# A change to a kernel

A Trainium2 kernel in raw Bass. Each change is traced through the code before it is run; then its result is given, and at the end why.

## The inputs

From the reference program:

~~~python
D_MODEL = 2048
BATCH = 1
SEQ = 256
DEPTH = 2
N_MIXERS = 2
PLE_DIM = 256
D_FF = ((8 * D_MODEL // 3 + 255) // 256) * 256
EPS = 1e-6
GM_WIDTH = D_MODEL
GM_CHUNK = 128
GM_HEAD_DIM = 128
GM_HEADS = GM_WIDTH // GM_HEAD_DIM
S5_WIDTH = D_MODEL
S5_GROUP = 16
S5_GROUPS = S5_WIDTH // S5_GROUP
S5_STATE = 64
DT_MIN = 1e-3
DT_MAX = 1e-1
N_A = (DEPTH + 1) // 2
N_B = DEPTH // 2
kernel_name = "hybrid_gmlp_s5_interleaved_trunk"
~~~

The reference program's inputs, by name, type and shape:

~~~text
x: float32 [1, 256, 2048]
p: float32 [2, 1, 256, 256]
norm_mix: float32 [2, 2048]
norm_ffn: float32 [2, 2048]
norm_ple: float32 [2, 2048]
norm_final: float32 [2048]
gm_w_in: float32 [1, 2048, 4096]
gm_ln_g: float32 [1, 2048]
gm_ln_b: float32 [1, 2048]
gm_w_s: float32 [1, 16, 128, 128]
gm_b_s: float32 [1, 16, 128]
gm_w_out: float32 [1, 2048, 2048]
s5_w_in: float32 [1, 2048, 2048]
s5_a_re: float32 [1, 128, 64]
s5_a_im: float32 [1, 128, 64]
s5_log_dt: float32 [1, 128]
s5_b_re: float32 [1, 128, 64, 16]
s5_b_im: float32 [1, 128, 64, 16]
s5_c_re: float32 [1, 128, 16, 64]
s5_c_im: float32 [1, 128, 16, 64]
s5_d: float32 [1, 2048]
s5_w_out: float32 [1, 2048, 4096]
ffn_w1: float32 [2, 2048, 5632]
ffn_w3: float32 [2, 2048, 5632]
ffn_w2: float32 [2, 5632, 2048]
ple_w_gate: float32 [2, 2048, 2048]
ple_w_proj: float32 [2, 256, 2048]
~~~

## The kernel

This version passes the check below. Parts that the changes do not touch are left out, as marked.

~~~python
import math
from contextlib import ExitStack
import concourse.bass as bass
from concourse import mybir
F32 = mybir.dt.float32
F32R = mybir.dt.float32r
I32 = mybir.dt.int32
ACT = mybir.ActivationFunctionType
ALU = mybir.AluOpType
AX = mybir.AxisListType
P = 128
TOK = 256
D = 2048
KB = D // P
DFF = 5632
NW = 512
QB = NW // P
NT = D // NW
TK = 2
RAWS = 7
HIS = 5
PLE = 256
EPS = 1e-6
HEADS = 16
FA, FB = 6, 5
GROUPS = 128
CH = 16
ST = 64
T = 8
NC = TOK // T
PAIRS = GROUPS // 2
QP = 4
GB = 8
DUOS = KB // 2
DP = 2 * QP
STAGES = [("v", NT, 8), ("us", NT, 8), ("out0", NT, 8),
          ("up0a", 2 * FA, 8), ("dn0a", NT, 2 * FA), ("up0b", 2 * FB, 8), ("dn0b", NT, 2 * FB), ("gate0", NT, 9),
          ("win", NT, 8), ("out1", 2 * NT, 8),
          ("up1a", 2 * FA, 8), ("dn1a", NT, 2 * FA), ("up1b", 2 * FB, 8), ("dn1b", NT, 2 * FB), ("gate1", NT, 9)]
# ... lines 40 to 49 stand in the diff
def plan():
    order = []
    for name, cols, depth in STAGES:
        if name in PAIRED:
            order += [(name, n, j) for n, j in paired(name, depth)]
            order += [(name, n, j) for n in range(2, cols) for j in range(depth)]
        elif name == "out1":
            order += [(name, n, j) for n, j in EARLY]
            order += [(name, n, j) for n in range(3, cols) for j in range(depth)]
        else:
            order += [(name, n, j) for n in range(cols) for j in range(depth)]
    return order
ORDER = plan()
TILES = len(ORDER)
INDEX = {key: t for t, key in enumerate(ORDER)}
DEPTH_OF = {name: depth for name, _, depth in STAGES}
def start(stage, n=0):
    return INDEX[stage, n, 0]
def end(stage, n):
    return max(INDEX[stage, n, j] for j in range(DEPTH_OF[stage])) + 1
def odd_up(stage, n):
    return stage[:2] == "up" and n % 2 == 1
def taken_by_dve(stage, n):
    return stage[:2] in ("dn",) or stage == "out0" or odd_up(stage, n)
COLUMNS = sorted(((end(s, n), s, n) for s, cols, _ in STAGES for n in range(cols)))
ACT_COUNT, Z_COUNT, X_COUNT = {}, {}, {}
for _, s_, n_ in COLUMNS:
    if not taken_by_dve(s_, n_):
        ACT_COUNT[s_, n_] = len(ACT_COUNT) + 1
    if s_ in ("us", "gate0", "gate1") or odd_up(s_, n_) or (s_ == "out1" and n_ % 2):
        Z_COUNT[s_, n_] = len(Z_COUNT) + 1
    if s_ in ("out0", "gate0", "gate1") or s_[:2] == "dn" or (s_ == "out1" and n_ % 2):
        X_COUNT[s_, n_] = len(X_COUNT) + 1
BANKS, OWNER = {}, {}
for s_, n_, j_ in ORDER:
    if j_ == 0:
        if (s_, n_) == ("out1", 2):
            BANKS[s_, n_] = 6
        else:
            c_ = len(OWNER)
            BANKS[s_, n_] = 2 * (c_ % 2)
            OWNER[c_] = (s_, n_)
TURN_OF = {key: c for c, key in OWNER.items()}
# ... lines 93 to 99 stand in the diff
quads("out0", range(NT), 0, 2, 2)
quads("up0a", range(1, 2 * FA, 2), 16, None, 1)
quads("up0b", range(1, 2 * FB, 2), 16, None, 1)
quads("dn0b", range(NT), 0, 4, 1)
quads("gate0", range(NT), 24, 1, 2)
quads("out1", range(1, 2 * NT, 2), 24, 3, 2)
quads("up1a", range(1, 2 * FA, 2), 0, None, 1)
quads("up1b", range(1, 2 * FB, 2), 0, None, 1)
quads("dn1b", range(NT), 24, 5, 1)
FIRST_Q = {}
for i_, q_ in enumerate(QUADS):
    FIRST_Q.setdefault(q_[0], i_)
AFTER = {q_[5]: i_ for i_, q_ in enumerate(QUADS) if q_[5] is not None and q_[6] is not None}
BY_PE = [q for q in range(len(QUADS)) if QUADS[q][6] is not None]
MOVED = [q for q in range(len(QUADS)) if QUADS[q][6] is None]
MOVED_OF = {QUADS[q][0:2]: k for k, q in enumerate(MOVED)}
OUT_GOES = [QUADS[q][5] for q in MOVED]
COMES_IN = [QUADS[q][5] + 3 for q in MOVED]
def moved_before(stage, n):
    return sum(end(*QUADS[q][0:2]) < end(stage, n) for q in MOVED)
OPERAND = {"v": (0, "x"), "us": (0, "x"), "out0": (16, "us"), "up0a": (0, "out0"), "dn0a": (16, "up0a"),
           "up0b": (0, "out0"), "dn0b": (16, "up0b"), "gate0": (0, "dn0b"), "win": (24, "gate0"), "out1": (0, None),
           "up1a": (24, "out1"), "dn1a": (0, "up1a"), "up1b": (24, "out1"), "dn1b": (0, "up1b"), "gate1": (24, "dn1b")}
RMS = {"v": 0, "us": 0, "up0a": 1, "up0b": 1, "gate0": 2, "win": 3, "up1a": 4, "up1b": 4, "gate1": 5}
BUILD_A = [start("up0a", 2 * b) + 9 for b in range(FA)] + [start("dn0a", n) + 5 for n in range(NT)]
BUILD_A += [start("up0b", 2 * b) + 9 for b in range(FB)] + [start("dn0b") + 5]
BUILD_B = [t + 3 for t in BUILD_A]
CT_AT = start("out0") + 11
MIX_AT = [start("us", n - n % 2) + 6 for n in range(NT)]
MIX_BANK = [6, 4, 6, 4]
NORM_AT = [start("us", 0) + 1, start("us", 0) + 4, start("us", 1), start("us", 1) + 4]
SET_AT = start("v", 1) + 2
WT_AT = start("v", 2) + 2
PT1_AT = start("up1a") + 5
LAST = start("gate1", NT - 1)
DEEP = DEPTH_OF["gate1"]
# ... lines 136 to 147 left out
G0 = start("gate0")
# ... lines 149 to 160 left out
        self.eng, self.sem, self.n = eng, sem, 0
# ... lines 162 to 165 left out
def trunk(nc, x, p, norm_mix, norm_ffn, norm_ple, norm_final, gm_w_in, gm_ln_g, gm_ln_b, gm_w_s, gm_b_s,
# ... lines 167 to 169 left out
    with ctx:
        def sem(name):
            return ctx.enter_context(nc.semaphore(name))
# ... lines 173 to 177 left out
        def place(name, shape, dt=F32, at=None):
# ... lines 179 to 181 left out
            if at is None:
# ... lines 183 to 186 left out
        X = place("X", [P, 2, D])
# ... lines 188 to 190 left out
        RAW = place("RAW", [P, RAWS, TK * NW])
        WLO = place("WLO", [P, RAWS, TK * NW], F32R, at=raw_at)
        WHI = place("WHI", [P, HIS, TK * NW], F32R)
# ... lines 194 to 197 left out
        ZT = place("ZT", [P, 4, QB, 2, 32], at=s_at)
        HT = place("HT", [P, 4, QB, 2, 32], at=z_at)
        pt_at = top[0]
        PT = place("PT", [P, 2, 2 * TOK], F32R)
        IDENT = place("IDENT", [P, P])
# ... lines 203 to 252 left out
        ROTP = f_view("ROTP", [P, 5, 2, PAIRS], 42)
# ... lines 254 to 267 left out
        TKK = [f_view(f"TK{i}", [P, 2, GB, P], 32 + 8 * i) for i in range(2)] + [op_view("TK2", [P, 2, GB, P], 16)]
# ... lines 269 to 272 left out
        SD = [op_view(f"SD{i}", [P, 2, DP, NC], 42 + 2 * i) for i in range(2)]
        RT = [op_view(f"RT{i}", [P, DP, NC], 46 + i) for i in range(2)]
        UT = place("UT", [P, 2, NW // 32, NC], at=pt_at)
        UP = [op_view(f"UP{i}", [P, 2, QB, QP, NC], 24 + 4 * i) for i in range(2)]
        YP = [place(f"YP{i}", [P, 2, T, 2, CH], at=(s_at, z_at)[i]) for i in range(2)]
        YG = place("YG", [P, 2, T, NC], at=s_at + 2 * KBYTE)
        VAL = f_view("VAL", [P, 2, NW], 0)
        GF = f_view("GF", [P, D], 0)
        ON = f_view("ON", [P, 2, D], 8)
        HIX = op_view("HIX", [P, DEEP, TK * NW], 0, F32R)
        LOX = [op_view("LOX0", [P, 3, TK * NW], 36, F32R), f_view("LOX1", [P, DEEP - 3, TK * NW], 24, F32R)]
        RAWX = [op_view("RAWX0", [P, 3, TK * NW], 36), f_view("RAWX1", [P, DEEP - 3, TK * NW], 24)]
        PS = ctx.enter_context(nc.psum_tensor("PS", [P, 8, NW], F32))
        tabq = nc.dram_tensor("tabq", (KB, P, QP * 2 * P), F32).ap()
        tabd = nc.dram_tensor("tabd", (KB, P, QP * 2 * P), F32).ap()
        tabk = nc.dram_tensor("tabk", (KB, P, T * P), F32).ap()
        tabe = nc.dram_tensor("tabe", (2, P, PAIRS * NC), F32).ap()
        ud = nc.dram_tensor("ud", (P, 2 * NW), F32).ap()
        cd = nc.dram_tensor("cd", (P, 4, 2 * KB * CH), F32).ap()
        zd = nc.dram_tensor("zd", (P, 2 * NW), F32).ap()
        raw_in = [sem(f"raw_in{s}") for s in range(RAWS)]
        raw_last = [sem(f"raw_last{j}") for j in range(DEEP)]
        hi_ready = sem("hi_ready")
        lo_ready = sem("lo_ready")
        split_used = sem("split_used")
        act_took = sem("act_took")
        z_ready = sem("z_ready")
        x_ready = sem("x_ready")
        turned = sem("turned")
        operand_hi = sem("operand_hi")
        operand_ready = sem("operand_ready")
        x_in = [sem(f"x_in{n}") for n in range(NT)]
        mix_in = sem("mix_in")
        vec_in = sem("vec_in")
        ident_ready = sem("ident_ready")
        vec_turned = sem("vec_turned")
        vec_ready = sem("vec_ready")
        ms_ready = sem("ms_ready")
        root_ready = sem("root_ready")
        rc_ready = sem("rc_ready")
        dve_chain = sem("dve_chain")
        pool_chain = sem("pool_chain")
        s5_in = sem("s5_in")
        p_in = sem("p_in")
        p1_in = sem("p1_in")
        ws_in = sem("ws_in")
        ws_masked = sem("ws_masked")
        ldt_spread = sem("ldt_spread")
        set_done = sem("set_done")
        p_ready = sem("p_ready")
        pt_hi = sem("pt_hi")
        pt_ready = sem("pt_ready")
        p_turned = sem("p_turned")
        wt_done = sem("wt_done")
        wt_ready = sem("wt_ready")
        ln_in = sem("ln_in")
        v_ready = sem("v_ready")
        ln_var = sem("ln_var")
        ln_root = sem("ln_root")
        mixed = sem("mixed")
        angle_ready = sem("angle_ready")
        sine_ready = sem("sine_ready")
        params_ready = sem("params_ready")
        c_in = sem("c_in")
# ... lines 337 to 381 left out
        def acc(stage, n):
            b = BANKS[stage, n]
            return PS[:, b:b + 2, :]
        def gate_of(th, c0, c1):
            bank = BANKS["gate1", NT - 1] + th if c0 == 0 else 4
            return PS[:, bank, c0:c1]
        def proj_of(th, c0, c1):
            return PS[:, 6 + th if c0 == 0 else 5, c0:c1]
        def feature_major(bank, h):
            return PS[:, bank + h, :].rearrange("p (k t) -> p k t", t=TOK)
# ... lines 392 to 403 left out
        def weight_of(stage, n, j):
# ... lines 405 to 407 left out
            if stage == "us":
# ... lines 409 to 424 left out
        def _(sp):
            done = [0]
            def load():
                t = done[0]
                w, k, col = weight_of(*ORDER[t])
                if t >= LAST:
                    sp.wait_ge(split_used, end("dn1b", NT - 1))
                elif t >= RAWS:
                    sp.wait_ge(split_used, t - (RAWS - 1))
                sp.dma_start(raw_of(t).rearrange("p (k n) -> p k n", k=TK),
                             w.rearrange("(k p) n -> p k n", p=P)[:, k:k + TK, col:col + NW]).then_inc(raw_sem(t), 16)
                done[0] += 1
            def move_out(k):
                sp.wait_ge(zt_ready, k + 1)
                sp.dma_start(zd[:, :], ZT[:, :, :, :, :].rearrange("p c m h a -> p (c m h a)")).then_inc(zd_out, 16)
            def move_in(k):
                sp.wait_ge(zd_out, 16 * (k + 1))
                for c in range(4):
                    sp.dma_start(HT[32 * c:32 * c + 32, :, :, :, :].rearrange("p i m h a -> p i (m h a)"),
                                 zd.rearrange("(i b) (c n) -> c b i n", i=4, c=4)[c]).then_inc(ht_in, 16)
            def loads_to(t):
                while done[0] <= min(t, TILES - 1):
                    load()
                    for k in range(len(MOVED)):
                        if done[0] - 1 == OUT_GOES[k]:
                            move_out(k)
                        if done[0] - 1 == COMES_IN[k]:
                            move_in(k)
# ... lines 453 to 462 stand in the diff
            load_x(3)
            rows = 2 * KB
            for v in (norm_ffn, norm_ple, norm_final, s5_d):
                v = v.rearrange("(k p) -> k p", p=P) if len(v.shape) == 1 else v.rearrange("l (k p) -> (l k) p", p=P)
                sp.dma_start(NAT[rows:rows + v.shape[0], :], v).then_inc(vec_in, 16)
                rows += v.shape[0]
            loads_to(start("out0") + 7)
            sp.wait_ge(mixed, NT)
            for ri, cw in enumerate((s5_c_re, s5_c_im)):
                sp.dma_start(CN[:, ri, :, :], cw[0].rearrange("(b g) c s -> (g c) b s", g=GB)).then_inc(c_in, 16)
            def load_b(b):
                if b:
                    sp.wait_ge(b_used, b)
                for ri, bw in enumerate((s5_b_re, s5_b_im)):
                    sp.dma_start(BRAW[:, ri, :, :], bw[0].rearrange("(q g) s c -> (g s) q c", g=2)[:, QP * b:QP * b + QP, :]
                                 ).then_inc(b_in, 16)
            loads_to(start("out0") + 12)
            load_b(0)
            for b in range(KB):
                loads_to(BUILD_A[b] + 6)
                if b + 1 < KB:
                    load_b(b + 1)
                loads_to(BUILD_A[b] + 10)
                sp.wait_ge(qs_ready, b + 1)
                for pb in range(4):
                    sp.dma_start(tabq[b].rearrange("(c j) (q s a) -> j q c s a", c=4, s=4, a=32)[:, :, :, pb, :],
                                 QS[32 * pb:32 * pb + 32, :, :, :]).then_inc(q_out, 16)
                sp.wait_ge(d_ready, b + 1)
                sp.dma_start(tabd[b], DT[b % 2][:, :, :, :, :].rearrange("p q r c j -> p (q r c j)")).then_inc(d_out, 16)
                if b == 0:
                    sp.wait_ge(rot_ready, 1)
                    for i in range(4):
# ... lines 495 to 497 left out
                        sp.dma_start(tabe[ri, :, size * half:size * half + size],
                                     ROT[:, ri, PAIRS // 2 * half:PAIRS // 2 * (half + 1), :].rearrange("p q k -> p (q k)")
                                     ).then_inc(rot_out, 16)
                if b % 2:
                    loads_to(BUILD_B[b] + 11)
                    for o in (b - 1, b):
                        sp.wait_ge(own_ready, o + 1)
                        sp.dma_start(tabk[o], EXP[o % 2][:, :, :, :].rearrange("p j c i -> p (j c i)")).then_inc(k_out, 16)
            for i in range(4):
                loads_to(W0 + 6 + i)
                if i == 0:
                    sp.wait_ge(root_ready, RMS["win"] + 1)
                for h in range(2):
                    for a in range(2):
                        sp.dma_start(ROOTU[32 * i + 16 * a:32 * i + 16 * a + 16, h:h + 1],
                                     ROOT[4 * h + i:P:8, a:a + 1]).then_inc(root_in, 16)
            loads_to(start("up1a") + 4)
            sp.dma_start(PN[:, :, :], p[1, 0].rearrange("(h p) d -> p h d", p=P)).then_inc(p1_in, 16)
            loads_to(start("gate1") + 4)
            sp.dma_start(GF[:, :], norm_final.unsqueeze(0).to_broadcast([P, D])).then_inc(g_in, 16)
            loads_to(TILES)
            sp.wait_ge(on_s, 1)
            sp.wait_ge(on_v, 1)
            sp.dma_start(out[0, 0:P, :], ON[:, 0, :]).then_inc(out_done, 16)
            sp.wait_ge(on_v, 2)
            sp.dma_start(out[0, P:TOK, D // 2:], ON[:, 1, D // 2:]).then_inc(out_done, 16)
            sp.wait_ge(out_done, 16 * 3)
        @block.gpsimd
        def _(pool):
            step = Chain(pool, pool_chain)
            G_ = nc.gpsimd
            pool.wait_ge(x_in[1], 16)
# ... lines 530 to 533 left out
            pool.wait_ge(x_in[NT - 1], 16)
# ... lines 535 to 563 left out
            for m in range(5):
                n = 1 << m
                for h in range(2):
                    pairs = slice(size * h, size * h + size)
                    old = ROT[:, :, pairs, 0:n]
                    turn = lambda ri: ROTP[:, m, ri, pairs].unsqueeze(1).unsqueeze(3).to_broadcast([P, 2, size, n])
                    G_.tensor_tensor(RA[:, :, :, 0:n], old, turn(0), ALU.mult)
                    step(G_.tensor_tensor(RB[:, :, :, 0:n], old, turn(1), ALU.mult))
# ... lines 572 to 577 left out
            for b in range(KB):
                pairs = slice(QP * b, QP * b + QP)
# ... lines 580 to 607 left out
                if b == 0:
                    pool.wait_ge(ct_ready, 64)
                    pool.wait_ge(split_used, start("up0a") + 12)
# ... lines 611 to 623 left out
            pool.wait_ge(split_used, end("dn0b", NT - 1))
# ... lines 625 to 634 left out
            def load_td(d, bl):
                if set_before(d) is not None:
# ... lines 637 to 664 left out
            for n in range(NT - 1):
                f = slice(NW * n, NW * n + NW)
                pool.wait_ge(x_ready, X_COUNT["gate1", n])
                G_.tensor_tensor(ON[:, :, f], X[:, :, f], GF[:, f].unsqueeze(1).to_broadcast([P, 2, NW]), ALU.mult).then_inc(xg_ready, 1)
        @block.scalar
        def _(act):
# ... lines 671 to 684 left out
            def high(q, halves=(0, 1)):
                stage, n, _, block_, row, _, bank = QUADS[q]
                if bank is None:
                    act.wait_ge(ht_in, 64 * (MOVED.index(q) + 1))
                for h in halves:
                    if bank is not None:
                        act.wait_ge(turned, 2 * BY_PE.index(q) + h + 1)
                    if row is None and bank is None:
                        A_.activation(OP[:, block_:block_ + QB, P * h:P * h + P].rearrange("p m (i a) -> p m i a", a=32),
                                      HT[:, :, :, h, :].rearrange("p i m a -> p m i a"), ACT.Copy).then_inc(operand_hi, 1)
                    elif row is None:
                        A_.activation(OP[:, block_ + 2 * h:block_ + 2 * h + 2, 0:TOK], feature_major(bank, h),
                                      ACT.Copy).then_inc(operand_hi, 1)
                    else:
                        for m in (2 * h, 2 * h + 1):
                            k = 4 * QUADS[q][2] + m
                            if bank is None:
                                last = A_.activation(OP[:, block_ + m, 0:TOK].rearrange("p (h i a) -> p h i a", h=2, a=32),
                                                     HT[:, :, m, :, :].rearrange("p i h a -> p h i a"),
                                                     ACT.Identity, scale=VEC[:, row, k:k + 1])
                            else:
                                high_, whole = OP[:, block_ + m, 0:TOK], feature_major(bank, h)[:, m - 2 * h, :]
                                if stage == "gate0":
# ... lines 708 to 710 left out
            def quad_of(stage, n, hook):
                q = FIRST_Q[stage] + n
                until(QUADS[q][5] + (QUADS[q][6] is not None))
                high(q)
            def take(stage, n, dst, func, scaled=True):
                if scaled:
                    act.wait_ge(rc_ready, RMS[stage] + 1)
                if dst is in_s and moved_before(stage, n):
                    act.wait_ge(zd_out, 16 * moved_before(stage, n))
                act.wait_ge(split_used, end(stage, n))
                for th in range(2):
                    if scaled:
                        last = A_.activation(dst(th), acc(stage, n)[:, th, :], func, scale=RC[:, RMS[stage], th:th + 1])
                    else:
                        last = A_.activation(dst(th), acc(stage, n)[:, th, :], func)
# ... lines 726 to 733 left out
            A_.activation(VEC[:, 0:2, :].rearrange("p v k -> p (v k)"), PS[:, 0, 0:2 * KB], ACT.Copy).then_inc(vec_ready, 1)
# ... lines 735 to 749 left out
            for n in range(NT):
                if n == 1:
                    until(SET_AT + 1)
                    act.wait_ge(set_done, 1)
                    A_.activation(VEC[:, 2:8, :].rearrange("p v k -> p (v k)"), PS[:, 6, 2 * P + 2 * KB:3 * P], ACT.Copy).then_inc(vec_ready, 1)
                    act.wait_ge(vec_ready, 2)
                    A_.activation(SA[:, :, :], PS[:, 6, 0:3 * PAIRS].rearrange("p (v k) -> p v k", v=3), ACT.Copy)
                    A_.activation(BSC[:, :], PS[:, 6, 3 * PAIRS:3 * PAIRS + HEADS], ACT.Copy).then_inc(p_ready, 1)
                    act.wait_ge(p_turned, 1)
                    A_.activation(PT[:, :, 0:TOK], PS[:, 7, :].rearrange("p (k t) -> p k t", t=TOK), ACT.Copy).then_inc(pt_hi, 1)
                if n == 2:
                    until(WT_AT + 1)
                    for i in range(2):
                        act.wait_ge(wt_done, i + 1)
                        A_.activation(WT[:, 8 * i:8 * i + 8, :].rearrange("p (b h) t -> p b (h t)", b=2),
                                      PS[:, 6 - 2 * i:8 - 2 * i, :], ACT.Copy).then_inc(wt_ready, 1)
# ... lines 766 to 770 left out
            for n in range(NT):
# ... lines 772 to 775 left out
                else:
                    quad_of("us", n - 1, 1)
                until(end("us", n))
                take("us", n, in_s, ACT.Gelu_apprx_tanh)
            quad_of("us", NT - 1, 1)
# ... lines 781 to 793 left out
            def tables(pair):
# ... lines 795 to 798 left out
                for b in (pair, pair + 1):
                    taps = PS[:, 6, P * (b % 2):P * (b % 2) + P].rearrange("p (c d) -> p c d", d=T)
# ... lines 801 to 803 left out
            def ups(stage, pairs, first_block=None):
                for i in range(pairs):
# ... lines 806 to 809 left out
                    if first_block is not None and (first_block + i) % 2:
                        tables(first_block + i - 1)
                    if stage == "up1a" and i == 0:
                        until(PT1_AT + 1)
                quad_of(stage, pairs - 1, 1)
            def downs(stage, i):
                for n in range(NT - 1):
                    quad_of(stage, n, 1)
                if stage == "dn0b":
# ... lines 819 to 831 left out
            ups("up0a", FA, 0)
# ... lines 833 to 836 left out
            downs("dn0b", 2)
            gates("gate0", 3)
# ... lines 839 to 851 left out
            def take_y(d):
# ... lines 853 to 858 left out
                for g in range(2):
                    last = A_.activation(YP[Y_HOME[d]][:, :, :, g, :].rearrange("p b i c -> p b c i"),
                                         PS[:, OUT_BANK[d] + g, 0:2 * P].rearrange("p (b c i) -> p b c i", b=2, i=T),
# ... lines 862 to 906 left out
            A_.activation(PT[:, :, 0:TOK], PS[:, 7, :].rearrange("p (k t) -> p k t", t=TOK), ACT.Copy).then_inc(pt_hi, 1)
            ups("up1a", FA)
            ups("up1b", FB)
            downs("dn1b", 5)
            for n in range(NT - 1):
                until(end("gate1", n) + (2 if n == NT - 2 else 0))
                take("gate1", n, in_s, ACT.Sigmoid)
            until(TILES)
            for i, (th, c0, c1) in enumerate(PARTS):
# ... lines 916 to 924 left out
                f = slice(0, D // 2 if th else 3 * NW)
# ... lines 926 to 929 left out
        def _(dve):
# ... lines 931 to 943 left out
            def low(q, halves=(0, 1)):
                stage, n, _, block_, row, _, bank = QUADS[q]
                for h in halves:
                    dve.wait_ge(operand_hi, 2 * q + h + 1)
                    if row is None and bank is None:
                        here = OP[:, block_:block_ + QB, :]
# ... lines 950 to 953 left out
                    elif row is None:
                        blocks = slice(block_ + 2 * h, block_ + 2 * h + 2)
                        V_.tensor_tensor(OP[:, blocks, TOK:2 * TOK], feature_major(bank, h),
                                         OP[:, blocks, 0:TOK].bitcast(F32), ALU.subtract).then_inc(operand_ready, 1)
                    else:
                        for m in (2 * h, 2 * h + 1):
                            k = 4 * QUADS[q][2] + m
                            b = block_ + m
                            if bank is None:
# ... lines 963 to 968 left out
                            else:
                                low_, whole = OP[:, b, TOK:2 * TOK], feature_major(bank, h)[:, m - 2 * h, :]
                                high_ = OP[:, b, 0:TOK].bitcast(F32)
                                if stage == "gate0":
# ... lines 973 to 975 left out
            def quad_of(stage, n, hook):
                q = FIRST_Q[stage] + n
                until(QUADS[q][5] + (2 if QUADS[q][6] is not None else 0))
# ... lines 979 to 990 left out
            def move_x(stage, n, c):
                if (stage, n) in MOVED_OF:
                    move(X[:, :, NW * c:NW * c + NW])
# ... lines 994 to 999 left out
                step(V_.bn_aggr(MV[:, 1, :], STAT[:, 1, 0:6 * NT]))
                step(V_.tensor_tensor(MSQ[:, :], MV[:, :, 0], MV[:, :, 0], ALU.mult))
                V_.tensor_tensor(MS[:, :], MSQ[:, :], MV[:, :, 1], ALU.add).then_inc(ms_ready, 1)
            def reciprocal(i):
                dve.wait_ge(root_ready, i + 1)
                V_.reciprocal(RC[:, i, :], ROOT[:, :]).then_inc(rc_ready, 1)
            step(V_.memset(IOTA[:, 0, :], 1.0))
            step(V_.tensor_tensor_scan(IOTA[:, 1, :], IOTA[:, 0, :], IOTA[:, 0, :], 0.0, ALU.mult, ALU.add))
            V_.memset(IDENT[:, :], 0.0)
            step(V_.transpose(IOTA[:, 2, :], IOTA[:, 1, :]))
            for i in range(4):
                r = slice(32 * i, 32 * i + 32)
                last = V_.tensor_tensor(IDENT[r, r], IOTA[r, 1, :], IOTA[r, 2, :], ALU.is_equal)
            last.then_inc(ident_ready, 1)
            V_.memset(EPSB[:, :], EPS)
            for g in range(2):
                V_.memset(HALF[ST * g:ST * g + ST, g:g + 1], 1.0)
                V_.memset(HALF[ST * g:ST * g + ST, 1 - g:2 - g], 0.0)
            dve.wait_ge(vec_ready, 1)
            low(0, (0,))
            section()
            low(0, (1,))
            section()
            low(1)
            section()
            section()
            low(2)
            section()
            section()
# ... lines 1029 to 1035 stand in the diff
            V_.tensor_copy(AN[:, 2, :].rearrange("q (g s) -> q g s", g=2),
                           LDN[:, :].unsqueeze(2).to_broadcast([PAIRS, 2, ST])).then_inc(ldt_spread, 1)
            until(start("v", 1))
            dve.wait_ge(ident_ready, 1)
            V_.tensor_reduce(MASKC[:, :], IDENT[:, :].rearrange("p (a c) -> p c a", c=CH), AX.X, ALU.add)
            reciprocal(0)
            stats_of_v = [0]
            def v_stats(n):
                dve.wait_ge(act_took, ACT_COUNT["v", n])
                stats(n, V)
            def pause():
                section()
                if stats_of_v[0] < NT - 1 and done[0] >= end("v", stats_of_v[0]) + HIS:
                    v_stats(stats_of_v[0])
                    stats_of_v[0] += 1
            def pause_until(t):
                while done[0] < t + HIS - 1:
                    pause()
            pause_until(SET_AT + 2)
            dve.wait_ge(pt_hi, 1)
            V_.tensor_tensor(PT[:, :, TOK:2 * TOK], PS[:, 7, :].rearrange("p (k t) -> p k t", t=TOK),
                             PT[:, :, 0:TOK].bitcast(F32), ALU.subtract).then_inc(pt_ready, 1)
            dve.wait_ge(p_ready, 1)
            W = lambda i: PW[:, i, :]
            LOG2E, MAGIC = 1.4426950408889634, 12582912.0
            def tt(o, a, b, op):
                step(V_.tensor_tensor(o, a, b, op))
            def ts(o, a, s1, s2, op0, op1):
                step(V_.tensor_scalar(o, a, s1, s2, op0, op1))
            def stt(o, a, s, b, op0, op1):
                step(V_.scalar_tensor_tensor(o, a, s, b, op0, op1))
            def exponential(dst, src, minus_one):
# ... lines 1068 to 1081 left out
                if minus_one:
                    ts(c, two_k, -1.0, 0.0, ALU.add, ALU.add)
                    tt(dst, q, c, ALU.add)
                else:
                    tt(dst, q, two_k, ALU.add)
# ... lines 1087 to 1162 left out
            def normalise(n):
                until(NORM_AT[n])
                f = slice(NW * n, NW * n + NW)
# ... lines 1166 to 1173 left out
            for n in range(NT):
                if n == 1:
                    normalise(2)
                if n:
                    quad_of("us", n - 1, 1)
                if n == 1:
                    normalise(3)
                until(end("us", n))
                dve.wait_ge(act_took, ACT_COUNT["us", n])
                dve.wait_ge(mixed, n + 1)
                free_z("us", n)
                for th in range(2):
                    for m in range(QB):
                        h = QB * n + m
                        c = slice(P * m, P * m + P)
                        last = V_.scalar_tensor_tensor(Z[:, th, c], PS[:, MIX_BANK[n] + th, c], BSC[:, h:h + 1], S[:, th, c],
                                                       ALU.add, ALU.mult)
                last.then_inc(z_ready, 1)
                move_z("us", n)
            quad_of("us", NT - 1, 1)
            def add_acc(stage, n):
                until(end(stage, n))
                dve.wait_ge(split_used, end(stage, n))
                xq = X[:, :, NW * n:NW * n + NW]
                V_.tensor_tensor(xq, xq, acc(stage, n), ALU.add).then_inc(x_ready, 1)
# ... lines 1199 to 1207 left out
            def residuals(stage, i, block=None):
                for n in range(NT):
                    if n == 0 and block is not None:
# ... lines 1211 to 1215 left out
                    stats(n, X)
                    if n < NT - 1 or stage == "dn0b":
# ... lines 1218 to 1223 left out
                if stage != "dn0b":
                    quad_of(stage, NT - 1, 1)
            residuals("out0", 1)
            def ups(stage, pairs, first_block=None):
                i_rms = RMS[stage]
                dve.wait_ge(rc_ready, i_rms + 1)
                for i in range(pairs):
# ... lines 1231 to 1233 left out
                    if first_block is not None:
# ... lines 1235 to 1239 left out
                    for th in range(2):
                        last = V_.scalar_tensor_tensor(Z[:, th, :], acc(stage, n)[:, th, :], RC[:, i_rms, th:th + 1], S[:, th, :],
# ... lines 1242 to 1245 left out
            def gated(stage, n, other):
# ... lines 1247 to 1251 left out
                xq = X[:, :, NW * c:NW * c + NW]
# ... lines 1253 to 1256 left out
                stats(c, X)
            def gates(stage):
                for n in range(NT):
                    until(end(stage, n))
                    gated(stage, n, PS[:, 6:8, :])
# ... lines 1262 to 1282 left out
            ups("up0a", FA, 0)
# ... lines 1284 to 1287 left out
            residuals("dn0b", 2, KB - 1)
            gates("gate0")
# ... lines 1290 to 1294 left out
            def take_increments(d):
                dve.wait_ge(in_done, d + 1)
                V_.transpose(CV[:, :, :].rearrange("p r (q k) -> p q r k", k=NC),
                             PS[:, 4 + d % 2, :].rearrange("p (q r s) -> p q r s", r=2, s=32)).then_inc(inc_free, 1)
# ... lines 1299 to 1365 left out
            V_.tensor_tensor(PT[:, :, TOK:2 * TOK], PS[:, 7, :].rearrange("p (k t) -> p k t", t=TOK),
                             PT[:, :, 0:TOK].bitcast(F32), ALU.subtract).then_inc(pt_ready, 1)
            ups("up1a", FA)
            for n in range(NT):
                add_acc("dn1a", n)
            ups("up1b", FB)
            residuals("dn1b", 5)
            for n in range(NT - 1):
                until(end("gate1", n) + (2 if n == NT - 2 else 0))
                gated("gate1", n, PS[:, 6:8, :])
            until(TILES)
            for i, (th, c0, c1) in enumerate(PARTS):
                f = slice(3 * NW + c0, 3 * NW + c1)
                chunk = 6 * (NT - 1 + (c0 > 0))
                dve.wait_ge(half_s, i + 1)
                step(V_.tensor_tensor(Z[:, th, c0:c1], S[:, th, c0:c1], proj_of(th, c0, c1), ALU.mult))
                step(V_.tensor_tensor(X[:, th, f], X[:, th, f], Z[:, th, c0:c1], ALU.add))
                if c1 < NW:
                    V_.tensor_tensor(ON[:, th, f], X[:, th, f], GF[:, f], ALU.mult)
                step(V_.bn_stats(STAT[:, th, chunk:chunk + 6], X[:, th, f]))
                if c1 < NW:
                    continue
                step(V_.bn_aggr(MV[:, th, :], STAT[:, th, 0:chunk + 6]))
                V_.scalar_tensor_tensor(MS[:, th:th + 1], MV[:, th, 0:1], MV[:, th, 0:1], MV[:, th, 1:2],
                                        ALU.mult, ALU.add).then_inc(ms_ready, 1)
                dve.wait_ge(root_ready, 7 + th)
                V_.reciprocal(RC[:, 6, th:th + 1], ROOT[:, th:th + 1]).then_inc(rc_ready, 1)
                dve.wait_ge(rc_ready, 7 + th)
                if th:
                    dve.wait_ge(xg_ready, NT - 1)
                    V_.tensor_scalar(ON[:, 1, D // 2:3 * NW + c0], ON[:, 1, D // 2:3 * NW + c0], RC[:, 6, 1:2], None, ALU.mult)
                V_.scalar_tensor_tensor(ON[:, th, f], X[:, th, f], RC[:, 6, th:th + 1], GF[:, f], ALU.mult, ALU.mult).then_inc(on_v, 1)
# ... lines 1398 to 1404 stand in the diff
                    for part in range(2):
# ... lines 1406 to 1413 stand in the diff
                    for th in range(2):
                        hi = OP_of(block_ + kk)[:, P * th:P * th + P]
                        last = T_.matmul(dst[:, th, :], hi, lo_of(t)[:, f], start=False, stop=last_one and kk == TK - 1)
# ... lines 1417 to 1426 stand in the diff
                    pe.wait_ge(operand_ready, 2 * q)
                    if stage == "out1":
                        pe.wait_ge(yp_ready, DUOS)
                    if row is None:
# ... lines 1431 to 1437 stand in the diff
                        last = T_.transpose(PS[:, bank + m // 2, at:at + P], src, IDENT[:, :])
                    if m % 2:
                        last.then_inc(turned, 1)
            def operands(source, k):
                q = FIRST_Q[source] + k // 2
                by_tokens = QUADS[q][4] is None and QUADS[q][6] is None
                return 2 * q + (2 if by_tokens else k % 2 + 1)
            def free(stage, n):
                c = TURN_OF.get((stage, n))
                if c is None or c < 2:
                    return
                s, m = OWNER[c - 2]
                if not taken_by_dve(s, m):
                    pe.wait_ge(act_took, ACT_COUNT[s, m])
                elif odd_up(s, m):
                    pe.wait_ge(z_ready, Z_COUNT[s, m])
                else:
                    pe.wait_ge(x_ready, X_COUNT[s, m])
            def set_up():
                pe.wait_ge(operand_ready, 8)
                pe.wait_ge(s5_in, 64)
                pe.wait_ge(ldt_spread, 1)
                for i in range(3):
                    T_.transpose(PS[:, 6, PAIRS * i:PAIRS * i + PAIRS], AN[:, i, :], IDENT[0:PAIRS, 0:PAIRS])
                pe.wait_ge(vec_in, 16 * 4)
                T_.transpose(PS[:, 6, 2 * P:3 * P], NAT[:, :], IDENT[:, :])
                T_.transpose(PS[:, 6, 3 * PAIRS:3 * PAIRS + HEADS], BS[:, :], IDENT[0:HEADS, 0:HEADS]).then_inc(set_done, 1)
            def turn_p(layer):
                pe.wait_ge(p1_in if layer else p_in, 16)
                if layer:
                    pe.wait_ge(act_took, ACT_COUNT["out1", 2])
                for f in range(2):
                    for th in range(2):
                        at = TOK * f + P * th
                        last = T_.transpose(PS[:, 7, at:at + P], PN[:, th, P * f:P * f + P], IDENT[:, :])
                last.then_inc(p_turned, 1)
            def turn_ws(i):
# ... lines 1475 to 1479 left out
                for h in range(8):
                    last = T_.transpose(PS[:, 6 - 2 * i + h // 4, P * (h % 4):P * (h % 4) + P], WN[:, 8 * i + h, :], IDENT[:, :])
                last.then_inc(wt_done, 1)
            def mix(n):
# ... lines 1484 to 1486 left out
                else:
                    pe.wait_ge(z_ready, Z_COUNT["us", n - 2])
                for th in range(2):
                    for m in range(QB):
                        h = QB * n + m
                        last = T_.matmul(PS[:, MIX_BANK[n] + th, P * m:P * m + P], WT[:, h, :], V[:, th, P * h:P * h + P], start=True, stop=True)
                last.then_inc(mixed, 1)
            def taps(pair):
                pe.wait_ge(d_ready, pair + 2)
                if pair:
                    pe.wait_ge(exp_ready, pair)
                for b in (pair, pair + 1):
                    f = slice(P * (b % 2), P * (b % 2) + P)
                    for ri in range(2):
                        for k in range(QP):
                            last = T_.matmul(PS[32 * k:32 * k + 32, 6, f], BB[b % 2][:, ri, k, :],
                                             DT[b % 2][:, k, ri, :, :].rearrange("p c j -> p (c j)"), start=(ri == 0), stop=(ri == 1),
                                             skip_group_check=True)
                last.then_inc(taps_done, 1)
            def hooks(t):
                if t in AFTER:
                    turn(AFTER[t])
            def run(stage, cols, other=None):
                depth = DEPTH_OF[stage]
                block_, source = OPERAND[stage]
                gate = stage[:4] == "gate"
                for t in range(start(stage), TILES):
                    name, n, j = ORDER[t]
                    if name != stage or n not in cols:
                        continue
                    if j == 0:
                        free(stage, n)
                    if gate and j == PROJ_AT:
                        pe.wait_ge(pt_ready, int(stage[4]) + 1)
                        if n:
                            pe.wait_ge(z_ready, Z_COUNT[stage, n - 1])
                        tile(t, PS[:, 6:8, :], 100, True, True)
                    else:
# ... lines 1525 to 1542 stand in the diff
                if t == SET_AT:
                    set_up()
                    turn_p(0)
                if t == WT_AT:
                    turn_ws(0)
                    turn_ws(1)
                for n in range(NT):
                    if t == MIX_AT[n]:
                        mix(n)
            run("v", range(1, NT), first_layer)
            for stage in ("us", "out0"):
                run(stage, range(NT), first_layer)
            def build(t):
                for b in range(1, KB, 2):
                    if t == BUILD_B[b]:
                        taps(b - 1)
            for stage, cols in (("up0a", 2 * FA), ("dn0a", NT), ("up0b", 2 * FB), ("dn0b", NT)):
                run(stage, range(cols), build)
            pe.wait_ge(exp_ready, KB)
            run("gate0", range(NT))
            def into_states(d):
                n, i = d // 2, d % 2
                pe.wait_ge(tq_in[i], 32 * (n + 1))
                pe.wait_ge(up_in, 64 * (n + 1))
                if d >= 2:
                    pe.wait_ge(inc_free, d - 1)
                for bl in range(2):
                    for q in range(QP):
                        at = ST * (QP * bl + q)
                        for g in range(2):
                            for half in range(2):
                                state = ST * g + 32 * half
                                last = T_.matmul(PS[state:state + 32, 4 + i, at:at + ST], UP[n % 2][:, g, 2 * i + bl, q, :],
                                                 TQ[i][:, bl, q, :, state:state + 32], start=True, stop=True)
                last.then_inc(in_done, 1)
            def out_of_states(d):
# ... lines 1579 to 1586 left out
                for bl in range(2):
                    f = slice(P * bl, P * bl + P)
                    for g in range(2):
                        for q in range(QP):
                            T_.matmul(PS[NC * q:NC * q + NC, bank + g, f], UP[n % 2][:, g, 2 * i + bl, q, :],
                                      TKK[tab][:, bl, 2 * q + g, :], start=(bl == 0), stop=False, skip_group_check=True)
                for bl in range(2):
                    f = slice(P * bl, P * bl + P)
                    for ri in range(2):
                        for q in range(QP):
                            for g in range(2):
                                half = slice(ST * g, ST * g + ST)
                                last = T_.matmul(PS[NC * q:NC * q + NC, bank + g, f], SD[i][half, ri, QP * bl + q, :],
                                                 TD[tab][half, bl, q, ri, :], start=False, stop=(ri == 1), skip_group_check=True)
                last.then_inc(out_of, 1)
            for t in range(W0, INDEX["out1", 2, 7] + 1):
# ... lines 1603 to 1607 left out
                if n == 0 and stage == "win":
                    pe.wait_ge(operand_ready, operands("gate0", j))
                if n == 0 and stage == "out1":
                    pe.wait_ge(y_ready, j + 1)
                tile(t, acc(stage, n), OPERAND[stage][0] + TK * j, j == 0, j == 7)
                if t in AFTER:
                    turn(AFTER[t])
# ... lines 1615 to 1619 left out
            for n in range(3, 2 * NT):
                free("out1", n)
                for j in range(8):
                    t = INDEX["out1", n, j]
                    tile(t, acc("out1", n), TK * j, j == 0, j == 7)
# ... lines 1625 to 1628 left out
            for stage, cols in (("up1a", 2 * FA), ("dn1a", NT), ("up1b", 2 * FB), ("dn1b", NT), ("gate1", NT - 1)):
                run(stage, range(cols), second_p)
            free("gate1", NT - 1)
            for th, c0, c1 in PARTS:
                for j in range(DEEP):
                    t = LAST + j
                    if j == PROJ_AT and th == 0:
                        pe.wait_ge(z_ready, Z_COUNT["gate1", NT - 2])
                    if th == 0:
                        pe.wait_ge(lo_ready, t + 1)
                    k = 100 if j == PROJ_AT else OPERAND["gate1"][0] + TK * (j - (j > PROJ_AT))
                    dst = proj_of(th, c0, c1) if j == PROJ_AT else gate_of(th, c0, c1)
                    for kk in range(TK):
                        f = slice(NW * kk + c0, NW * kk + c1)
                        hi = OP_of(k + kk)[:, P * th:P * th + P]
                        lo = OP_of(k + kk)[:, TOK + P * th:TOK + P * th + P]
                        begin, finish = j in (0, PROJ_AT) and kk == 0, j in (PROJ_AT, DEEP - 1) and kk == TK - 1
                        T_.matmul(dst, hi, hi_of(t)[:, f], start=begin, stop=False)
                        T_.matmul(dst, hi, lo_of(t)[:, f], start=False, stop=False)
                        last = T_.matmul(dst, lo, hi_of(t)[:, f], start=False, stop=finish)
# ... lines 1649 to 1665 left out
~~~

## The check

Each version is built for the chip and then run in the instruction-level simulator with its race detector on. The run must end, and the outputs must be finite and agree with the reference within bounds. A version can fail by a data race, a semaphore race, a deadlock, NaN or inf, wrong values, a read of memory that it has not written, or a refusal by the build. The simulator fills memory that was never written with NaN and refuses most reads of bytes that still belong to an earlier tile.

## Change 1, to the kernel above

~~~diff
--- before.py
+++ after.py
@@ -40,10 +40,10 @@
 PROJ_AT = 4
 EARLY = [(n, j) for j in range(4) for n in (0, 1)] + [(2, j) for j in range(4)]
 EARLY += [(n, j) for j in range(4, 8) for n in (0, 1, 2)]
-PAIRED = ("up0a", "up1a", "gate1")
+PAIRED = ("up0a", "gate0", "up1a", "gate1")
 def paired(name, depth):
     late = [j for j in range(depth) if j >= depth - 2]
-    if name == "gate1":
+    if name in ("gate0", "gate1"):
         early = [j for j in range(depth) if j < depth - 2]
         return [(0, j) for j in early] + [(1, j) for j in early if j != PROJ_AT] + [(n, j) for n in (0, 1) for j in late] + [(1, PROJ_AT)]
     return [(n, j) for n in (0, 1) for j in range(depth - 2)] + [(n, j) for n in (0, 1) for j in late]
@@ -93,7 +93,7 @@
 QUADS = [("x", n, n, 4 * n, 0, None, 4 + 2 * (n % 2)) for n in range(NT)]
 def quads(stage, cols, block, row, after):
     for i, n in enumerate(cols):
-        last = i == len(cols) - 1 and stage in ("us", "dn0b") or stage == "gate0"
+        last = i == len(cols) - 1 and stage in ("us",) or stage == "gate0"
         at = end(stage, n) + (after if last else 6 if row is None else 7)
         QUADS.append((stage, n, i, block + 4 * i, row, at, 4 if last else None))
 quads("us", range(NT), 16, None, 2)
@@ -453,10 +453,14 @@
             def load_x(n):
                 sp.dma_start(X[:, :, NW * n:NW * n + NW],
                              x[0].rearrange("(h p) d -> p h d", p=P)[:, :, NW * n:NW * n + NW]).then_inc(x_in[n], 16)
-            load_x(0)
+            def load_first(h):
+                c = slice(NW // 2 * h, NW // 2 * h + NW // 2)
+                sp.dma_start(X[:, :, c], x[0].rearrange("(h p) d -> p h d", p=P)[:, :, c]).then_inc(x_in[0], 16)
+            load_first(0)
+            load()
+            load_first(1)
             load()
             load_x(1)
-            load()
             load()
             load_x(2)
             load()
@@ -1029,7 +1033,7 @@
             low(3)
             for n in range(NT):
                 section()
-                dve.wait_ge(x_in[n], 16)
+                dve.wait_ge(x_in[n], 16 * (1 + (n == 0)))
                 stats(n, X)
             moments()
             dve.wait_ge(s5_in, 64)
@@ -1398,7 +1402,7 @@
         @block.tensor
         def _(pe):
             T_ = nc.tensor
-            def tile(t, dst, block_, first, last_one, between=None):
+            def tile(t, dst, block_, first, last_one):
                 pe.wait_ge(hi_ready, t + 1)
                 for kk in range(TK):
                     f = slice(NW * kk, NW * kk + NW)
@@ -1406,8 +1410,6 @@
                         for th in range(2):
                             x_part = OP_of(block_ + kk)[:, TOK * part + P * th:TOK * part + P * th + P]
                             T_.matmul(dst[:, th, :], x_part, hi_of(t)[:, f], start=first and kk == 0 and part == 0, stop=False)
-                if between is not None:
-                    turn(between)
                 pe.wait_ge(lo_ready, t + 1)
                 for kk in range(TK):
                     f = slice(NW * kk, NW * kk + NW)
@@ -1417,10 +1419,10 @@
                 last.then_inc(split_used, 1)
             def OP_of(k):
                 return PT[:, k - 100, :] if k >= 100 else OP[:, k, :]
-            def turn(q):
+            def turn(q, halves=(0, 1)):
                 stage, n, i, _, row, _, bank = QUADS[q]
                 if stage == "x":
-                    pe.wait_ge(x_in[n], 16)
+                    pe.wait_ge(x_in[n], 16 * (1 + (n == 0 and 1 in halves)))
                     if n >= 2:
                         pe.wait_ge(operand_ready, 2 * (q - 1))
                 else:
@@ -1431,7 +1433,7 @@
                         pe.wait_ge(z_ready, Z_COUNT[stage, n])
                     else:
                         pe.wait_ge(x_ready, X_COUNT[stage, n])
-                for m in range(QB):
+                for m in [2 * h + e for h in halves for e in range(2)]:
                     for th in range(2):
                         src = Z[:, th, P * m:P * m + P] if row is None else X[:, th, NW * i + P * m:NW * i + P * m + P]
                         at = TOK * (m % 2) + P * th
@@ -1525,18 +1527,21 @@
                         k = j - (gate and j > PROJ_AT)
                         if n == 0:
                             pe.wait_ge(operand_ready, operands(source, k))
-                        tile(t, acc(stage, n), block_ + TK * k, j == 0, j == depth - 1, between=1 if t == 0 else None)
+                        tile(t, acc(stage, n), block_ + TK * k, j == 0, j == depth - 1)
                     hooks(t)
                     if other is not None:
                         other(t)
             pe.wait_ge(ident_ready, 1)
-            for _ in range(12):
+            for _ in range(6):
                 T_.transpose(PS[:, 3, 0:P], IDENT[:, :], IDENT[:, :])
             pe.wait_ge(mix_in, 16)
             T_.transpose(PS[:, 0, 0:2 * KB], NAT[0:2 * KB, :], IDENT[0:2 * KB, 0:2 * KB]).then_inc(vec_turned, 1)
-            turn(0)
+            turn(0, (0,))
+            for _ in range(4):
+                T_.transpose(PS[:, 3, 0:P], IDENT[:, :], IDENT[:, :])
+            turn(0, (1,))
             def prologue(t):
-                if t in (1, 2):
+                if t in (0, 1, 2):
                     turn(t + 1)
             run("v", range(1), prologue)
             def first_layer(t):
~~~

### Trace

1. The diff, hunk by hunk.
- Hunk 1: `gate0` joins `PAIRED` and takes the `gate1` order; touches `ORDER`, `INDEX`, `end("gate0", n)`, the turn hooks, banks 4 to 7.
- Hunk 2: the last `dn0b` quad loses `last`, so bank 4 becomes `None` (DMA route through `ZT`, `zd`, `HT`); touches `BY_PE`, `MOVED`, `AFTER`, `OUT_GOES`, `COMES_IN`.
- Hunk 3: `load_x(0)` becomes two DMAs of 256 columns, both `.then_inc(x_in[0], 16)`, with one weight `load()` between them.
- Hunk 4: VectorE waits for `x_in[0]` at 32.
- Hunks 5 and 6: `tile` loses `between`.
- Hunk 7: `turn` gains `halves`; TensorE waits for `x_in[0]` at 16 for half 0 and at 32 for half 1.
- Hunk 8: the loop over `m` follows `halves`.
- Hunk 9: warm-up of 6 plus 4 transposes into bank 3; `turn(0, (0,))`, `turn(0, (1,))`; `turn(1)` moves to `prologue(0)`.

2. Hunk 3, the increments. The sync queue issues `load_first(0)`, `load()`, `load_first(1)`, `load()`, `load_x(1)`. Three `load()` calls stand before `load_x(2)` now (two, then one), as before. In `load`, t = 0 is below `RAWS` = 7 and below `LAST`, so neither `sp.wait_ge(split_used, ...)` runs, and no `wait_ge(x_in[0], ...)` stands between the halves. Half 0 writes `X[:, :, 0:256]`, half 1 writes `X[:, :, 256:512]`. Both are in flight together, and `x_in[0]` ends at 32.

3. Hunk 7, the wait. For `turn(0, (0,))`: n = 0, `1 in halves` is false, so the line is `pe.wait_ge(x_in[0], 16)`. Then m = 0, 1 read `X[:, th, 0:128]` and `X[:, th, 128:256]`, the bytes of half 0. Does the value 16 mean that half 0 has landed? The Trainium skill, "DMA: Bandwidth & Descriptors", states that each of up to 16 engines posts its own +1, that completion is not first-in first-out per issuing engine, and that when two DMAs in flight share a semaphore a wait for 16 can be filled by early completions of the later one. Each half spans 128 partitions and uses 16 engines, so 10 increments of half 0 and 6 of half 1 meet the wait. The preceding TensorE waits are `ident_ready` and `mix_in`; `mix_in` is another semaphore and says nothing of half 0. This is a wait that different increments can meet, and it stands ahead of the first read of `X` by TensorE. A read of unlanded `X` would follow from it.

4. The waits at 32. `turn(0, (1,))` waits for 16·(1+1) = 32 and reads columns 256 to 511; 32 needs both DMAs complete. VectorE's `dve.wait_ge(x_in[n], 16 * (1 + (n == 0)))` gives 32, 16, 16, 16 for n = 0 to 3, matching the increments. GpSimd waits on `x_in[1]` and `x_in[3]`, unchanged. ScalarE's opening lines 735 to 749 are left out.

5. Counts of `turned`. `if m % 2: last.then_inc(turned, 1)` fires at m = 1 in the first call and m = 3 in the second, so quad 0 still gives 1 and 2, as `2 * BY_PE.index(q) + h + 1` expects. Targets are bank 4 for m = 0, 1 and bank 5 for m = 2, 3: ScalarE reading bank 4 while TensorE writes bank 5 touches another bank.

6. The added transposes write `PS[:, 3, 0:P]`. The first real user of bank 3 is column ("v", 1), `BANKS` = 2, whose first matmul has `start=True`, later on the same engine; the Trainium skill, "PSUM — Partial Sum Buffer", states that matmuls complete in program order. No other engine reads bank 3 then.

7. Removal of `between`. `turn(1)` ran inside tile 0 before `lo_ready`; it now runs after tile 0, waiting on `x_in[1]` at 16 and writing banks 6, 7. Tile 0 needs `operands("x", 0)` = 1, tile 1 needs 2, tile 2 needs quad 1 half 0, value 3, which `turn(1)` after tile 0 can feed. Could `lo_ready` for tile 0 sit behind `low(1)`? VectorE runs `low(0, (0,))`, `section()`, `low(0, (1,))`, `section()`, `low(1)`; the sections come first. `section` and ScalarE's matching order are in lines left out. No printed wait closes a cycle.

8. Hunk 2, the moved `dn0b` quad. With E = `end("dn0b", 3)` = G0, row is 4, so `at` = E + 7; `OUT_GOES` = G0+7 and `COMES_IN` = G0+10 in the load count. The quad fills `OP` blocks 12 to 15. In the new order, depth 9: column 0 j = 0..6 at G0..G0+6, column 1 j = 0,1,2,3,5,6 at G0+7..G0+12, (0,7), (0,8) at G0+13, G0+14, (1,7), (1,8) at G0+15, G0+16, (1,4) at G0+17. Blocks 12 to 15 are k = 6, 7, so j = 7, 8, first at G0+13 behind `operand_ready` = 2q+1 and 2q+2. The load of G0+10 needs `split_used` ≥ G0+4, reached without that quad, so `move_in` is issued in time. `move_x` tests `MOVED_OF`, so VectorE follows; the line `if n < NT - 1 or stage == "dn0b":` and ScalarE's `if stage == "dn0b":` have bodies left out.

9. Hunk 1, banks of `gate0`. Now `end("gate0", 0)` = G0+15 and `end("gate0", 1)` = G0+18. The turn of quad ("gate0", 0) sits at G0+17, after tile (1,4), into banks 4, 5, behind `x_ready`. Tile (1,4) waits `z_ready` for ("gate0", 0) before overwriting banks 6, 7; that needs only `split_used` ≥ G0+15 and the VectorE work of `gated`. The turn of ("gate0", 1) sits at G0+20, behind `operand_ready` ≥ 2q, so banks 4, 5 have been read. Columns 0 and 1 hold alternate pairs, 0-1 and 2-3, each guarded by `free`. `until(end + ...)` inside `gates` runs ahead by a lookahead defined in lines left out; the printed lines show no cycle.

10. Weighing. The shared `x_in[0]` with a wait at 16 is in the printed lines, exists on every schedule because nothing orders the second DMA's increments after that wait, and comes in the first instructions of the run. Anything in the `gate0` reordering lies far later and is not shown by the printed lines. The forecast is a semaphore race at `pe.wait_ge(x_in[0], 16)` in `turn(0, (0,))`, with a data race on `X[:, :, 0:256]` as the second way it could be reported.

Verdict before the run: it fails with a semaphore race (chance of passing: 7 in 100).

### Result

The version failed with a semaphore race.

~~~text
SemaphoreRace: PE (I-9249) waits for semaphore $125 x_in0 >= 16, which can be met by SP (I-147) (incremented it to 16) and also by SP (I-149) (incremented it to 32): on hardware the wait may pass after either.
~~~

## Trying a fix

Step 3 found this fault: PE's I-9249 is the wait at 16 in `turn(0, (0,))`, and SP's I-147 and I-149 are the two `load_first` DMAs on `x_in[0]`. The second half needs its own semaphore, awaited by PE's half 1 and by VectorE.

~~~diff
--- before.py
+++ after.py
@@ -303,4 +303,5 @@
         operand_ready = sem("operand_ready")
         x_in = [sem(f"x_in{n}") for n in range(NT)]
+        x_late = sem("x_late")
         mix_in = sem("mix_in")
         vec_in = sem("vec_in")
@@ -456,5 +457,5 @@
             def load_first(h):
                 c = slice(NW // 2 * h, NW // 2 * h + NW // 2)
-                sp.dma_start(X[:, :, c], x[0].rearrange("(h p) d -> p h d", p=P)[:, :, c]).then_inc(x_in[0], 16)
+                sp.dma_start(X[:, :, c], x[0].rearrange("(h p) d -> p h d", p=P)[:, :, c]).then_inc((x_in[0], x_late)[h], 16)
             load_first(0)
             load()
@@ -1034,5 +1035,7 @@
             for n in range(NT):
                 section()
-                dve.wait_ge(x_in[n], 16 * (1 + (n == 0)))
+                dve.wait_ge(x_in[n], 16)
+                if n == 0:
+                    dve.wait_ge(x_late, 16)
                 stats(n, X)
             moments()
@@ -1423,5 +1426,7 @@
                 stage, n, i, _, row, _, bank = QUADS[q]
                 if stage == "x":
-                    pe.wait_ge(x_in[n], 16 * (1 + (n == 0 and 1 in halves)))
+                    pe.wait_ge(x_in[n], 16)
+                    if n == 0 and 1 in halves:
+                        pe.wait_ge(x_late, 16)
                     if n >= 2:
                         pe.wait_ge(operand_ready, 2 * (q - 1))
~~~

Each semaphore now takes one DMA's 16, so a wait at 16 names one half. VectorE awaits both, and PE's half 1 awaits `x_late`. One more semaphore is needed, a small risk. The larger one is hidden: the moved `dn0b` quad and the paired `gate0` order run through left-out lines of VectorE and ScalarE, where a deadlock or a race over `HT` may show. A pass is somewhat likelier than not. Chance of passing: 60 in 100.

The patched version passed the check.

The run confirms that the split load, with one semaphore per half, passes together with the rest of change 1; no hunk was tested alone, and the patched version was not run on a chip. The patch cures the fault and gives up nothing: `turn(0, (0,))` can still start before half 1 lands. A semaphore of its own is one cure and not the only one: a wait on the sync queue for the first half's 16 before `load_first(1)` would also order the increments, but the two halves would then no longer be in flight together. For half 1, TensorE's repeated wait on `x_in[0]` is already met. The forecast's deadlock or `HT` race, a guess at left-out lines, did not appear.

## Why change 1 failed

The deciding rule is that an increment which a wait does not count is safe if it is ordered after that wait, or after the increments that the wait counted. The second half's was ordered after neither. On a chip, the per-engine increments named in step 3 could let TensorE transpose `X[:, :, 0:256]` before it has landed. Before the change, one DMA alone raised `x_in[0]`.

The trace in hindsight. Step 3 decided it, together with the two unordered increments of step 2; both steps hold. Steps 4, 7, 8 and 9 rested in part on left-out lines: ScalarE's opening, `section`, the bodies under `stage == "dn0b"` and the lookahead of `until`. In step 9, "needs only" is too strong: `taken_by_dve` is false for `gate0`, so ScalarE takes that column, and the lines of `gated` that would wait for it are left out. The patched version keeps the `gate0` order, the DMA route of the last `dn0b` quad and the moved `turn(1)`, so those doubts are closed, taken together, for the simulator's check; on a chip they are not run. The read of unlanded `X` named in step 3, which step 10 calls a data race, comes from the same wait and is removed by the same repair.

To carry over. When one DMA is split in two so that a reader can start on the first part, check that no increment of the other part can help to meet the reader's wait. Either give each part its own semaphore, or order the other part's increment after that wait or after the increments that the wait counts. Where a shared semaphore has neither order, only the full total is safe to wait for, and it shows that both parts have landed.
